# A change to a kernel

A Trainium2 kernel in raw Bass. Each change is traced through the code before it is run; then its result is given, and at the end why.

## The inputs

From the reference program:

~~~python
D_MODEL = 2048
BATCH = 1
SEQ = 512
DEPTH = 1
CHUNK = 64
MIX_WIDTH = D_MODEL
RET_WIDTH = MIX_WIDTH // 2
LRU_WIDTH = MIX_WIDTH - RET_WIDTH
RET_HEADS = 8
RET_HEAD_DIM = RET_WIDTH // RET_HEADS
LRU_BLOCKS = 8
LRU_BLOCK_DIM = LRU_WIDTH // LRU_BLOCKS
CONV_WIDTH = 4
LRU_C = 8.0
ROPE_BASE = 10000.0
PEER_HEADS = 8
PEER_QUERY_DIM = 256
PEER_HALF = PEER_QUERY_DIM // 2
N_KEYS = 128
N_EXPERTS = N_KEYS * N_KEYS
PEER_TOPK = 16
PEER_TOKEN_BLOCK = 128
IN_COLS = 4 * RET_WIDTH + 2 * LRU_WIDTH
DN_ALPHA = (2.0 * DEPTH) ** 0.25
DN_BETA = (8.0 * DEPTH) ** -0.25
LN_EPS = 1e-5
GN_EPS = 1e-6
kernel_name = "hybrid_retention_rglru_peer_deepnorm"
~~~

The reference program's inputs, by name, type and shape:

~~~text
x: float32 [1, 512, 2048]
positions: int32 [1, 512]
w_in: float32 [1, 2048, 6144]
w_out: float32 [1, 2048, 2048]
conv_w: float32 [1, 4, 1024]
conv_b: float32 [1, 1024]
w_ra: float32 [1, 8, 128, 128]
b_ra: float32 [1, 1024]
w_ri: float32 [1, 8, 128, 128]
b_ri: float32 [1, 1024]
lru_lambda: float32 [1, 1024]
ln1_g: float32 [1, 2048]
ln1_b: float32 [1, 2048]
w_pq: float32 [1, 2048, 2048]
sub_keys: float32 [1, 8, 2, 128, 128]
peer_u: float32 [1, 16384, 2048]
peer_v: float32 [1, 16384, 2048]
ln2_g: float32 [1, 2048]
ln2_b: float32 [1, 2048]
~~~

## The kernel

This version passes the check below. Parts that the changes do not touch are left out, as marked.

~~~python
from contextlib import ExitStack
import concourse.bass as bass
from concourse import mybir
F32 = mybir.dt.float32
I32 = mybir.dt.int32
U32 = mybir.dt.uint32
ALU = mybir.AluOpType
ACT = mybir.ActivationFunctionType
AX = mybir.AxisListType
P = 128
SEQ = 512
D = 2048
TT = SEQ // P
KT = D // P
HEADS = 8
CHUNK = 64
K = 16
NKEYS = 128
NW = 4
BANK = 512
COLS = 512
NG = 8
ALPHA = 2.0 ** 0.25
LN_EPS = 1e-5
GN_EPS = 1e-6
LRU_C = 8.0
NEG = -3.0e38
ROUND = 1.5 * 2.0 ** 23
U_VG, U_LRU, U_QK, U_OUT, U_PQ, U_END = 0, 16, 32, 48, 64, 80
def two_pi_parts():
    import math
    parts, rest = [], 2 * math.pi
    for n in range(4):
        step = 2.0 ** (-9 - 12 * n)
        part = float(int(rest / step)) * step if n < 3 else rest
        parts.append(part)
        rest -= part
    return parts
def build(nc, x_tok, x_t, positions, w_units, gate_w, chan, sub_t, ln1_t, ln_rows, peer_u, peer_v,
          ident_c, decay_c, freq_c, iota_c, out):
    ctx = ExitStack()
    with ctx:
        def sb(name, shape, dt=F32):
            return ctx.enter_context(nc.sbuf_tensor(name, shape, dt))
        def sem(name):
            return ctx.enter_context(nc.semaphore(name))
        big = sb("big", [P, KT * SEQ + 2 * NKEYS])
        vg = sb("vg", [P, TT, D])
        ring = sb("ring", [P, NG, D])
        h_tok = sb("h_tok", [P, TT, D])
        rows = sb("rows", [P, 2, D])
        work = sb("work", [P, 10 * BANK])
        mid = sb("mid", [P, 4 * BANK])
        ident = sb("ident", [P, P])
        iota = sb("iota", [P, K])
        chan_sb = sb("chan_sb", [P, 8, HEADS])
        c8 = sb("c8", [P, HEADS])
        small = sb("small", [P, 128])
        topk = sb("topk", [P, 200])
        gates = sb("gates", [P, 2, K])
        eidx = sb("eidx", [P, 2, K], U32)
        freq = sb("freq", [P, 1])
        ln1_col = sb("ln1_col", [P, 2, KT])
        xT = big[:, 0:KT * SEQ].rearrange("p (k t) -> p k t", k=KT)
        keys = big[:, :].rearrange("p (g n) -> p g n", n=2 * NKEYS)
        keys_by_unit = big[:, 0:KT * SEQ].rearrange("p (t m n) -> p t m n", t=TT, n=NKEYS)
        hT = vg[:, :, :].rearrange("p t d -> p (t d)").rearrange("p (k t) -> p k t", k=KT)
        mixT = ring[:, 0:4, :].rearrange("p s d -> p (s d)").rearrange("p (k t) -> p k t", k=KT)
        wslot = [ring[:, NG - NW + s, :] for s in range(NW)]
# ... lines 70 to 77 left out
        probs = work[:, 6 * BANK:10 * BANK].rearrange("p (i t) -> p i t", i=TT)
        normed = mid[:, 2 * BANK:3 * BANK].rearrange("p (c e) -> p c e", c=TT)
        qpT = [w[0], w[1]]
        diag = work[:, 0:4 * BANK].rearrange("p (j t) -> p j t", j=K)
        y_out = work[:, 4 * BANK:8 * BANK]
        s_cp, s_low = work[:, 4096:4352], work[:, 4352:4480]
        cand, cand_low = work[:, 4480:4736], work[:, 4736:4992]
        pick = mid[:, 0:256].rearrange("p (k j) -> p k j", j=K)
        pick2 = mid[:, 256:512].rearrange("p (k j) -> p k j", j=K)
        alpha_id = mid[:, 512:640]
        act_u = mid[:, 640:656]
        act_g = mid[:, 656:672]
        wgt = mid[:, 672:688]
        v1, v2 = topk[:, 0:16], topk[:, 16:32]
        i1, i2, ci = topk[:, 32:48].bitcast(U32), topk[:, 48:64].bitcast(U32), topk[:, 64:80].bitcast(U32)
        i1f, i2f = topk[:, 80:96], topk[:, 96:112]
        vs = topk[:, 112:128]
        c1, c2 = topk[:, 128:144].bitcast(U32), topk[:, 144:160].bitcast(U32)
        cf, e1 = topk[:, 160:176], topk[:, 176:192]
        ssum, rsum = topk[:, 192:193], topk[:, 193:194]
        stats = small[:, 0:96].rearrange("p (t c s) -> p t c s", t=TT, c=4)
        mv = small[:, 96:104].rearrange("p (t s) -> p t s", t=TT)
        sd, rstd = small[:, 104:108], small[:, 108:112]
# ... lines 101 to 103 left out
        psum = ctx.enter_context(nc.psum_tensor("psum", [P, 8, BANK], F32))
        def bank(n):
            return psum[:, n, :]
        x_landed = [sem(f"x_landed{n}") for n in range(4)]
        w_landed = [sem(f"w_landed{n}") for n in range(NW)]
        consts_landed = sem("consts_landed")
# ... lines 110 to 113 left out
        rows2_landed = sem("rows2_landed")
        sub_landed = sem("sub_landed")
        units_done = sem("units_done")
# ... lines 117 to 133 left out
        var_ready = sem("var_ready")
        sd_ready = sem("sd_ready")
# ... lines 136 to 140 left out
        ln1_normed = sem("ln1_normed")
        h_tr = sem("h_tr")
        h_copied = sem("h_copied")
        h_ready = sem("h_ready")
        qp_copied = sem("qp_copied")
        key_mm = sem("key_mm")
        keys_copied = sem("keys_copied")
        picked = sem("picked")
        exp_in = sem("exp_in")
        exp_out = sem("exp_out")
        g_landed = [sem(f"g_landed{n}") for n in range(NG)]
        slot_seen_free = sem("slot_seen_free")
        u_used = sem("u_used")
        v_used = sem("v_used")
        gelu_out = sem("gelu_out")
        diag_ready = sem("diag_ready")
        acc_read = sem("acc_read")
        y_ready = sem("y_ready")
        y_stored = sem("y_stored")
        y_free = sem("y_free")
        out_v = out.rearrange("b (t p) d -> (b t) p d", p=P)
        block = ctx.enter_context(nc.Block())
        @block.sync
        def _(sp):
            for s in range(NW):
                sp.dma_start(xT[:, 4 * s:4 * s + 4, :], x_t[s]).then_inc(x_landed[s], 16)
                sp.dma_start(wslot[s], w_units[s]).then_inc(w_landed[s], 16)
            with sp.Fori(1, U_END // NW) as r:
                for s in range(NW):
                    sp.wait_ge(units_done, NW * r + s + 1 - NW)
                    sp.dma_start(wslot[s], w_units[NW * r + s]).then_inc(w_landed[s], 16)
            sp.sem_inc(y_free, 1)
            with sp.Fori(0, TT) as t:
                sp.wait_ge(y_ready, t + 1)
                sp.dma_start(out_v[t], y_out).then_inc(y_stored, 16)
                sp.wait_ge(y_stored, 16 * (t + 1))
                sp.sem_inc(y_free, 1)
        @block.scalar
        def _(act):
            act.dma_start(chan_sb[:, :, :], chan).then_inc(consts_landed, 16)
            act.dma_start(freq[:, :], freq_c).then_inc(consts_landed, 16)
            act.dma_start(pos_i, positions.partition_broadcast(P)).then_inc(consts_landed, 16)
            act.dma_start(ident[:, :], ident_c).then_inc(consts_landed, 16)
            act.dma_start(iota[:, :], iota_c).then_inc(consts_landed, 16)
            act.dma_start(ln1_col[:, :, :], ln1_t).then_inc(consts_landed, 16)
            act.dma_start(decay, decay_c).then_inc(decay_landed, 16)
            act.dma_start(h_tok[:, :, :], x_tok).then_inc(tok_landed, 16)
            act.wait_ge(lam_ready, 1)
            act.activation(lam[2], lam[1], ACT.Exp, scale=-1.0).then_inc(lam_ready, 1)
# ... lines 190 to 230 left out
            def peer_q(n, p):
                act.wait_ge(units_done, U_PQ + n + 1)
                if not isinstance(n, int) or n >= 2:
                    act.wait_ge(key_mm, n - 1)
                act.activation(qpT[p], bank(p), ACT.Copy).then_inc(qp_copied, 1)
            def peer_s(n, p):
                act.wait_ge(key_mm, n + 1)
                act.activation(keys_by_unit[:, :, bass.ds(n, 1), :].rearrange("p t a n -> p t (a n)"),
                               bank(2 + p).rearrange("p (t n) -> p t n", t=TT),
                               ACT.Copy).then_inc(keys_copied, 1)
# ... lines 241 to 246 left out
                    peer_q(4 * r + m, m % 2)
                    peer_s(4 * r + m - 1, (m - 1) % 2)
            peer_s(15, 1)
            act.wait_ge(h_ready, 1)
            act.dma_start(rows[:, :, :], ln_rows[2:4].partition_broadcast(P)).then_inc(rows2_landed, 16)
            def softmax(g):
                act.wait_ge(exp_in, g + 1)
                act.activation(e1, cf, ACT.Exp, accum_out=ssum).then_inc(exp_out, 1)
            softmax(0)
            with act.Fori(0, TT) as t:
                with act.Fori(0, HEADS) as h:
                    act.wait_ge(u_used, (t * HEADS + h) * K + K)
                    act.activation(act_g, act_u, ACT.Gelu_apprx_tanh).then_inc(gelu_out, 1)
                    softmax(t * HEADS + h + 1)
                act.wait_ge(var_ready, HEADS + 2 + t)
                act.activation(sd[:, 0:1], sd[:, 0:1], ACT.Sqrt).then_inc(sd_ready, 1)
        @block.gpsimd
        def _(pool):
            for p in range(2):
                pool.dma_start(wgate[:, p, :, :], gate_w[p]).then_inc(gate_landed[p], 16)
            with pool.Fori(1, HEADS // 2) as r:
                for p in range(2):
                    pool.wait_ge(gates_mm, 2 * r + p - 1)
                    pool.dma_start(wgate[:, p, :, :], gate_w[2 * r + p]).then_inc(gate_landed[p], 16)
            def gather(slot, table, par, j):
                pool.sem_inc(slot_seen_free, 1)
                pool.indirect_dma_start(ring[:, slot, :], None, table,
                                        bass.IndirectOffsetOnAxis(eidx[:, par, j:j + 1], 0)
                                        ).then_inc(g_landed[slot], 16)
            with pool.Fori(0, TT * HEADS // 2) as r:
                for par in range(2):
                    g = 2 * r + par
                    pool.wait_ge(picked, g + 1)
                    for j in range(K):
                        s = j % NG
                        if j < NG:
                            pool.wait_ge(v_used, K * g + j + NG + 1)
                        else:
                            pool.wait_ge(u_used, K * g + j - NG + 1)
                        gather(s, peer_u, par, j)
                    for j in range(K):
                        s = j % NG
                        if j < NG:
                            pool.wait_ge(u_used, K * g + j + NG + 1)
                        else:
                            pool.wait_ge(v_used, K * g + K + j - NG + 1)
                        gather(s, peer_v, par, j)
        @block.vector
        def _(dve):
            dve.wait_ge(consts_landed, 16 * 6)
            lam_in = chan_sb[:, 7, :]
            dve.scalar_tensor_tensor(out=lam[1], in0=lam_in, scalar=-1.0, in1=lam_in, op0=ALU.mult, op1=ALU.max).then_inc(lam_ready, 1)
            dve.wait_ge(lam_ready, 2)
# ... lines 300 to 349 left out
            def conv(g, p):
                dve.wait_ge(units_done, U_LRU + 2 * g + 1)
                src = bank(4 * p)
                def tap(n):
                    return chan_sb[:, n, bass.ds(g, 1)]
                dve.tensor_scalar(xc[p], src, tap(3), tap(4), ALU.mult, ALU.add)
                for back in range(1, 4):
                    dve.drain()
                    last = dve.scalar_tensor_tensor(out=xc[p][:, back:SEQ], in0=src[:, 0:SEQ - back],
                                                    scalar=tap(3 - back), in1=xc[p][:, back:SEQ],
                                                    op0=ALU.mult, op1=ALU.add)
                last.then_inc(conv_done, 1)
# ... lines 362 to 389 left out
            def rotate(src, dst, done):
                dve.tensor_tensor(rot[0], src, cosT, ALU.mult)
                dve.tensor_tensor(rot[1][0:64], src[64:128], sinT[64:128], ALU.mult)
                dve.tensor_tensor(rot[1][64:128], src[0:64], sinT[0:64], ALU.mult)
                dve.drain()
                dve.tensor_tensor(dst, rot[0], rot[1], ALU.add).then_inc(done, 1)
                dve.drain()
            def rotate_q(h, p):
                dve.wait_ge(units_done, U_QK + 2 * h + 1)
                rotate(bank(p), qT[p], rot_q)
            def rotate_k(h, p):
                dve.wait_ge(units_done, U_QK + 2 * h + 2)
                rotate(bank(2 + p), kT[p], rot_k)
            def mask(h):
                for i in range(TT):
                    n = SEQ - P * i
                    dve.wait_ge(scores_mm, TT * h + i + 1)
                    dve.tensor_tensor(probs[:, i, 0:n], bank(4 + i % 2)[:, 0:n],
                                      decay[:, bass.ds(h, 1), 0:n].rearrange("p a t -> p (a t)"),
                                      ALU.mult).then_inc(masked, 1)
# ... lines 410 to 465 left out
            for t in range(TT):
                dve.tensor_scalar(h_tok[:, t, :], h_tok[:, t, :], mv[:, t, 0:1], rstd[:, t:t + 1],
                                  ALU.subtract, ALU.mult).then_inc(ln1_normed, 1)
            dve.wait_ge(rows_landed, 16)
            dve.wait_ge(h_tr, KT)
            for t in range(TT):
                dve.drain()
                dve.tensor_tensor(h_tok[:, t, :], h_tok[:, t, :], rows[:, 0, :], ALU.mult)
                dve.drain()
                last = dve.tensor_tensor(h_tok[:, t, :], h_tok[:, t, :], rows[:, 1, :], ALU.add)
            last.then_inc(h_ready, 1)
            def top16(vals, idx, src, low):
                dve.max(vals[:, 0:8], src)
                dve.drain()
                dve.max_index(idx[:, 0:8], vals[:, 0:8], src)
                dve.match_replace(low, vals[:, 0:8], src, NEG)
                dve.drain()
                dve.max(vals[:, 8:16], low)
                dve.drain()
                dve.max_index(idx[:, 8:16], vals[:, 8:16], low)
                dve.drain()
            def over_j(ap):
                return ap.rearrange("p (k a) -> p k a", a=1).broadcast_to([P, K, K])
            def over_k(ap):
                return ap.rearrange("p (a j) -> p a j", a=1).broadcast_to([P, K, K])
            def choose(g, par):
                dve.drain()
                dve.tensor_copy(s_cp, keys[:, bass.ds(g, 1), :].rearrange("p a n -> p (a n)"))
                dve.drain()
                top16(v1, i1, s_cp[:, 0:NKEYS], s_low)
                top16(v2, i2, s_cp[:, NKEYS:2 * NKEYS], s_low)
                dve.tensor_tensor(cand.rearrange("p (k j) -> p k j", j=K), over_j(v1), over_k(v2), ALU.add)
                dve.tensor_copy(i1f, i1)
                dve.tensor_copy(i2f, i2)
                dve.drain()
                top16(vs, ci, cand, cand_low)
                dve.tensor_scalar(c1, ci, 4, None, ALU.logical_shift_right)
                dve.tensor_scalar(c2, ci, 15, None, ALU.bitwise_and)
                dve.drain()
                dve.tensor_copy(cf, c1)
                dve.drain()
                dve.tensor_tensor(pick, over_j(cf), over_k(iota[:, :]), ALU.is_equal)
                dve.drain()
                dve.tensor_tensor(pick2, pick, over_k(i1f), ALU.mult)
                dve.drain()
                dve.tensor_reduce(e1, pick2, AX.X, ALU.add)
                dve.tensor_copy(cf, c2)
                dve.drain()
                dve.tensor_tensor(pick, over_j(cf), over_k(iota[:, :]), ALU.is_equal)
                dve.drain()
                dve.tensor_tensor(pick2, pick, over_k(i2f), ALU.mult)
                dve.drain()
                dve.tensor_reduce(cf, pick2, AX.X, ALU.add)
                dve.drain()
                dve.scalar_tensor_tensor(out=eidx[:, par, :], in0=e1, scalar=float(NKEYS), in1=cf,
                                         op0=ALU.mult, op1=ALU.add).then_inc(picked, 1)
                dve.drain()
                dve.tensor_scalar(cf, vs, vs[:, 0:1], None, ALU.subtract).then_inc(exp_in, 1)
                dve.wait_ge(exp_out, g + 1)
                dve.reciprocal(rsum, ssum)
                dve.drain()
                dve.tensor_scalar(gates[:, par, :], e1, rsum, None, ALU.mult)
                dve.drain()
            dve.wait_ge(keys_copied, 2 * HEADS)
            dve.tensor_scalar(alpha_id, ident[:, :], ALPHA, None, ALU.mult)
            dve.memset(keys[:, TT * HEADS, :], 0.0)
            dve.drain().then_inc(acc_read, 1)
            choose(0, 0)
            dve.wait_ge(rows2_landed, 16)
            with dve.Fori(0, TT) as t:
                with dve.Fori(0, HEADS // 2) as hp:
                    for par in range(2):
                        g = t * HEADS + 2 * hp + par
                        row = h_tok[:, bass.ds(t, 1), :].rearrange("p a d -> p (a d)")
                        for j in range(K):
                            s = j % NG
                            dve.wait_ge(g_landed[s], 16 * (4 * g + j // NG + 1))
                            dve.scalar_tensor_tensor(out=ring[:, s, :], in0=ring[:, s, :], scalar=1.0,
                                                     in1=row, op0=ALU.mult, op1=ALU.mult,
                                                     accum_out=act_u[:, j:j + 1]).then_inc(u_used, 1)
                        dve.wait_ge(gelu_out, g + 1)
                        dve.tensor_tensor(wgt, act_g, gates[:, par, :], ALU.mult)
                        dve.drain()
                        dve.wait_ge(v_used, K * g + K)
                        dve.tensor_tensor(diag, ident[:, :].rearrange("p (a t) -> p a t", a=1).broadcast_to([P, K, P]),
                                          wgt.rearrange("p (j a) -> p j a", a=1).broadcast_to([P, K, P]),
                                          ALU.mult).then_inc(diag_ready, 1)
                        choose(g + 1, 1 - par)
                dve.wait_ge(v_used, K * HEADS * (t + 1) + K)
                for c in range(4):
                    dve.bn_stats(stats[:, 0, c, :], bank(c))
                dve.drain()
                dve.bn_aggr(mv[:, 0, :], stats[:, 0, :, :])
                dve.drain()
                dve.tensor_scalar(sd[:, 0:1], mv[:, 0, 1:2], LN_EPS, None, ALU.add).then_inc(var_ready, 1)
                dve.wait_ge(sd_ready, HEADS + 2 + t)
                dve.reciprocal(rstd[:, 0:1], sd[:, 0:1])
                dve.drain()
                dve.wait_ge(y_free, t + 1)
                dve.tensor_scalar(y_out, psum[:, 0:4, :].rearrange("p a n -> p (a n)"), mv[:, 0, 0:1],
                                  rstd[:, 0:1], ALU.subtract, ALU.mult).then_inc(acc_read, 1)
                dve.drain()
                dve.tensor_tensor(y_out, y_out, rows[:, 0, :], ALU.mult)
                dve.drain()
                dve.tensor_tensor(y_out, y_out, rows[:, 1, :], ALU.add).then_inc(y_ready, 1)
        @block.tensor
        def _(pe):
            def stationary_unit(dst, slot, source, wait=None):
                wt = wslot[slot].rearrange("p (k n) -> p k n", n=P)
                for k in range(KT):
                    if wait is not None:
                        pe.wait_ge(wait, k + 1)
                    mm = pe.matmul(dst, wt[:, k, :], source[:, k, :], start=(k == 0), stop=(k == KT - 1))
                mm.then_inc(units_done, 1)
# ... lines 580 to 602 left out
            def lru_gates(g, p):
                pe.wait_ge(gate_landed[p], 8 * (g - p) + 16)
                pe.wait_ge(conv_done, g + 1)
                pe.matmul(bank(4 * p + 2), wgate[:, p, 0, :], xc[p], start=True, stop=True)
                pe.matmul(bank(4 * p + 3), wgate[:, p, 1, :], xc[p], start=True, stop=True).then_inc(gates_mm, 1)
            def lru_block(g, p, first):
                pe.wait_ge(w_landed[2 * p], 16 * (U_LRU // 4) + 8 * (g - p) + 16)
                if not first:
                    pe.wait_ge(lru_done, g - 1)
                stationary_unit(bank(4 * p), 2 * p, xT)
            def lru_block_gr(g, p):
                pe.wait_ge(w_landed[2 * p + 1], 16 * (U_LRU // 4) + 8 * (g - p) + 16)
                stationary_unit(bank(4 * p + 1), 2 * p + 1, xT)
# ... lines 616 to 628 left out
            def head_q(h, p, first):
                pe.wait_ge(w_landed[2 * p], 16 * (U_QK // 4) + 8 * (h - p) + 16)
                if not first:
                    pe.wait_ge(rot_q, h - 1)
                stationary_unit(bank(p), 2 * p, xT)
            def head_k(h, p, first):
                pe.wait_ge(w_landed[2 * p + 1], 16 * (U_QK // 4) + 8 * (h - p) + 16)
                if not first:
                    pe.wait_ge(rot_k, h - 1)
                stationary_unit(bank(2 + p), 2 * p + 1, xT)
            def scores(h, p, first=False):
                pe.wait_ge(rot_q, h + 1)
                pe.wait_ge(rot_k, h + 1)
                for i in range(TT):
                    if not (first and i < 2):
                        pe.wait_ge(masked, TT * h + i - 1)
                    pe.matmul(bank(4 + i % 2)[:, 0:SEQ - P * i], kT[p][:, P * i:P * i + P],
                              qT[p][:, P * i:SEQ], start=True, stop=True).then_inc(scores_mm, 1)
            def outputs(h, p):
                pe.wait_ge(masked, TT * (h + 1))
                for c in range(TT):
                    for i in range(c + 1):
                        mm = pe.matmul(bank(6 + p)[:, P * c:P * c + P], probs[:, i, P * (c - i):P * (c - i + 1)],
                                       vg[:, i, bass.ds(P * h, P)], start=(i == 0), stop=(i == c))
                mm.then_inc(o_mm, 1)
# ... lines 654 to 669 left out
            def turn_retention(q):
                if q != 2:
                    return
                for h in range(HEADS):
                    pe.wait_ge(ret_done, h + 1)
                    if h >= 3:
                        pe.wait_ge(ret_copied, h - 2)
                    for t in range(TT):
                        mm = pe.transpose(bank(4 + h % 3)[:, P * t:P * t + P],
                                          vg[:, t, 1024 + P * h:1024 + P * h + P], ident[:, :])
                    mm.then_inc(ret_tr, 1)
                pe.wait_ge(ret_copied, HEADS)
# ... lines 682 to 695 left out
            def queries(n, p, slot, r, first):
                pe.wait_ge(w_landed[slot], 16 * (U_PQ // 4 + r + 1))
                if not first:
                    pe.wait_ge(qp_copied, n - 1)
                stationary_unit(bank(p), slot, hT)
            def key_scores(n, p, first):
                pe.wait_ge(qp_copied, n + 1)
                if not first:
                    pe.wait_ge(keys_copied, n - 1)
                for t in range(TT):
                    mm = pe.matmul(bank(2 + p)[:, P * t:P * t + P], qpT[p][:, P * t:P * t + P],
                                   sub_sb[:, bass.ds(n, 1), :].rearrange("p a k -> p (a k)"),
                                   start=True, stop=True)
                mm.then_inc(key_mm, 1)
# ... lines 710 to 717 left out
                    queries(n, m % 2, m, r, False)
                    key_scores(n - 1, (m - 1) % 2, False)
            key_scores(15, 1, False)
            pe.sem_inc(v_used, K)
            with pe.Fori(0, TT) as t:
                pe.wait_ge(acc_read, t + 1)
                for c in range(4):
                    pe.matmul(bank(c), alpha_id, h_tok[:, bass.ds(t, 1), c * BANK:(c + 1) * BANK
                                                       ].rearrange("p a d -> p (a d)"),
                              start=True, stop=False, skip_group_check=True)
                with pe.Fori(0, HEADS) as h:
                    g = t * HEADS + h
                    pe.wait_ge(diag_ready, g + 1)
                    for j in range(K):
                        s = j % NG
                        pe.wait_ge(g_landed[s], 16 * (4 * g + 2 + j // NG + 1))
                        for c in range(4):
                            mm = pe.matmul(bank(c), diag[:, j, :], ring[:, s, c * BANK:(c + 1) * BANK],
                                           start=False, stop=True, skip_group_check=True)
                        mm.then_inc(v_used, 1)
_OUT_SHAPE = (1, SEQ, D)
def _constants():
    import numpy as np
    half = P // 2
    freq = (10000.0 ** (-(np.arange(half, dtype=np.float32)) / np.float32(half))).astype(np.float32)
    m = np.arange(P)[:, None]
    c = np.arange(SEQ)[None, :]
    same, later = c // CHUNK == m // CHUNK, c // CHUNK > m // CHUNK
    gap = np.where(same, np.abs(c - m), c - m).astype(np.float64)
    decay = np.zeros((P, HEADS, SEQ), np.float32)
    for h in range(HEADS):
        gamma = 1.0 - 2.0 ** (-5.0 - h)
        decay[:, h, :] = np.where(same | later, gamma ** np.maximum(gap, 0.0), 0.0) * P ** -0.5
    return {
        "ident_c": np.eye(P, dtype=np.float32),
        "decay_c": decay,
        "freq_c": np.concatenate([freq, freq])[:, None],
        "iota_c": np.tile(np.arange(K, dtype=np.float32), (P, 1)),
    }
def _stationary(wt, columns):
    return wt[:, columns].reshape(KT, P, -1, P).transpose(2, 1, 0, 3).reshape(-1, P, KT * P)
def _moving(wt, order):
    t = wt.reshape(KT, P, -1, COLS)[order]
    return t.reshape(4, 4, P, -1, COLS).transpose(3, 0, 2, 1, 4).reshape(-1, P, 4 * COLS)
def kernel(x, positions, w_in, w_out, conv_w, conv_b, w_ra, b_ra, w_ri, b_ri, lru_lambda,
# ... lines 763 to 767 left out
    def turns(a, b):
        return np.concatenate([np.r_[s + P * n:s + P * n + P] for n in range(HEADS) for s in (a, b)])
    natural = list(range(KT))
# ... lines 771 to 778 left out
        np.asarray(a)[0] for a in (conv_b, b_ra, b_ri, lru_lambda)]
    arrays = {
        "x_tok": np.ascontiguousarray(x.reshape(TT, P, D).transpose(1, 0, 2)),
        "x_t": np.ascontiguousarray(x.T.reshape(4, 4, P, SEQ).transpose(0, 2, 1, 3)),
        "positions": np.ascontiguousarray(positions),
        "w_units": np.ascontiguousarray(units),
        "gate_w": np.ascontiguousarray(np.stack([np.asarray(w_ra)[0], np.asarray(w_ri)[0]], 1)
                                       .transpose(0, 2, 1, 3)),
        "chan": np.ascontiguousarray(np.stack(per_channel).reshape(8, HEADS, P).transpose(2, 0, 1)),
        "sub_t": np.ascontiguousarray(np.asarray(sub_keys)[0].reshape(KT, NKEYS, P).transpose(2, 0, 1)),
# ... lines 789 to 796 left out
    aps = {n: nc.dram_tensor(n, a.shape, mybir.dt.from_np(a.dtype), kind="ExternalInput").ap()
           for n, a in arrays.items()}
    out = nc.dram_tensor("out", _OUT_SHAPE, F32, kind="ExternalOutput").ap()
    build(nc, out=out, **aps)
# ... lines 801 to 803 left out
~~~

## The check

Each version is built for the chip and then run in the instruction-level simulator with its race detector on. The run must end, and the outputs must be finite and agree with the reference within bounds. A version can fail by a data race, a semaphore race, a deadlock, NaN or inf, wrong values, a read of memory that it has not written, or a refusal by the build. The simulator fills memory that was never written with NaN and refuses most reads of bytes that still belong to an earlier tile.

## Change 1, to the kernel above

~~~diff
--- before.py
+++ after.py
@@ -20,13 +20,18 @@
 BANK = 512
 COLS = 512
 NG = 8
+NG1 = 4
+EXPERTS = NKEYS * NKEYS
+CHUNKS = EXPERTS // COLS
+DENSE = TT - 1
 ALPHA = 2.0 ** 0.25
 LN_EPS = 1e-5
 GN_EPS = 1e-6
 LRU_C = 8.0
 NEG = -3.0e38
 ROUND = 1.5 * 2.0 ** 23
-U_VG, U_LRU, U_QK, U_OUT, U_PQ, U_END = 0, 16, 32, 48, 64, 80
+U_VG, U_LRU, U_QK, U_OUT, U_PQ, U_PEER = 0, 16, 32, 48, 64, 80
+U_END = U_PEER + NW * CHUNKS
 def two_pi_parts():
     import math
     parts, rest = [], 2 * math.pi
@@ -36,8 +41,8 @@
         parts.append(part)
         rest -= part
     return parts
-def build(nc, x_tok, x_t, positions, w_units, gate_w, chan, sub_t, ln1_t, ln_rows, peer_u, peer_v,
-          ident_c, decay_c, freq_c, iota_c, out):
+def build(nc, x_tok, x_t, positions, w_units, u_units, gate_w, chan, sub_t, ln1_t, ln_rows, peer_u, peer_v,
+          ident_c, decay_c, freq_c, iota_c, base_c, out):
     ctx = ExitStack()
     with ctx:
         def sb(name, shape, dt=F32):
@@ -57,9 +62,8 @@
         c8 = sb("c8", [P, HEADS])
         small = sb("small", [P, 128])
         topk = sb("topk", [P, 200])
-        gates = sb("gates", [P, 2, K])
-        eidx = sb("eidx", [P, 2, K], U32)
         freq = sb("freq", [P, 1])
+        base = sb("base", [P, TT * HEADS + 1])
         ln1_col = sb("ln1_col", [P, 2, KT])
         xT = big[:, 0:KT * SEQ].rearrange("p (k t) -> p k t", k=KT)
         keys = big[:, :].rearrange("p (g n) -> p g n", n=2 * NKEYS)
@@ -78,16 +82,21 @@
         probs = work[:, 6 * BANK:10 * BANK].rearrange("p (i t) -> p i t", i=TT)
         normed = mid[:, 2 * BANK:3 * BANK].rearrange("p (c e) -> p c e", c=TT)
         qpT = [w[0], w[1]]
-        diag = work[:, 0:4 * BANK].rearrange("p (j t) -> p j t", j=K)
-        y_out = work[:, 4 * BANK:8 * BANK]
-        s_cp, s_low = work[:, 4096:4352], work[:, 4352:4480]
-        cand, cand_low = work[:, 4480:4736], work[:, 4736:4992]
+        score_st = work[:, 0:3072].rearrange("p (b t e) -> p b t e", b=2, t=DENSE)
+        s_cp, s_low = work[:, 3072:3328], work[:, 3328:3456]
+        cand, cand_low = work[:, 3456:3712], work[:, 3712:3968]
+        eidx = work[:, 3968:4496].bitcast(U32)
+        vidx = work[:, 4496:5024].bitcast(U32)
+        gates = mid[:, 768:1296]
+        acc0 = rows[:, 0, :]
+        rows2 = vg[:, 0:2, :]
         pick = mid[:, 0:256].rearrange("p (k j) -> p k j", j=K)
         pick2 = mid[:, 256:512].rearrange("p (k j) -> p k j", j=K)
-        alpha_id = mid[:, 512:640]
-        act_u = mid[:, 640:656]
-        act_g = mid[:, 656:672]
-        wgt = mid[:, 672:688]
+        act_u = mid[:, 512:544].rearrange("p (b j) -> p b j", b=2)
+        act_g = mid[:, 544:560]
+        wgt = mid[:, 560:576]
+        eidx_st = mid[:, 576:608].bitcast(U32).rearrange("p (b j) -> p b j", b=2)
+        vidx_st = mid[:, 608:640].bitcast(U32).rearrange("p (b j) -> p b j", b=2)
         v1, v2 = topk[:, 0:16], topk[:, 16:32]
         i1, i2, ci = topk[:, 32:48].bitcast(U32), topk[:, 48:64].bitcast(U32), topk[:, 64:80].bitcast(U32)
         i1f, i2f = topk[:, 80:96], topk[:, 96:112]
@@ -141,11 +150,9 @@
         ln1_normed = sem("ln1_normed")
         h_tr = sem("h_tr")
         h_copied = sem("h_copied")
-        h_ready = sem("h_ready")
         qp_copied = sem("qp_copied")
         key_mm = sem("key_mm")
         keys_copied = sem("keys_copied")
-        picked = sem("picked")
         exp_in = sem("exp_in")
         exp_out = sem("exp_out")
         g_landed = [sem(f"g_landed{n}") for n in range(NG)]
@@ -153,11 +160,16 @@
         u_used = sem("u_used")
         v_used = sem("v_used")
         gelu_out = sem("gelu_out")
-        diag_ready = sem("diag_ready")
-        acc_read = sem("acc_read")
+        score_bank_done = sem("score_bank_done")
+        score_copied = sem("score_copied")
+        score_stored = [sem("score_stored0"), sem("score_stored1")]
+        staged = sem("staged")
+        val_landed = [sem("val_landed0"), sem("val_landed1")]
+        wgt_ready = sem("wgt_ready")
         y_ready = sem("y_ready")
         y_stored = sem("y_stored")
-        y_free = sem("y_free")
+        products = nc.dram_tensor("products", (DENSE * P * EXPERTS, 1), F32, kind="Internal").ap()
+        products_v = products.rearrange("(t p e) a -> p t (e a)", t=DENSE, e=EXPERTS)
         out_v = out.rearrange("b (t p) d -> (b t) p d", p=P)
         block = ctx.enter_context(nc.Block())
         @block.sync
@@ -165,16 +177,21 @@
             for s in range(NW):
                 sp.dma_start(xT[:, 4 * s:4 * s + 4, :], x_t[s]).then_inc(x_landed[s], 16)
                 sp.dma_start(wslot[s], w_units[s]).then_inc(w_landed[s], 16)
-            with sp.Fori(1, U_END // NW) as r:
+            with sp.Fori(1, U_PEER // NW) as r:
                 for s in range(NW):
                     sp.wait_ge(units_done, NW * r + s + 1 - NW)
                     sp.dma_start(wslot[s], w_units[NW * r + s]).then_inc(w_landed[s], 16)
-            sp.sem_inc(y_free, 1)
-            with sp.Fori(0, TT) as t:
+            with sp.Fori(0, CHUNKS) as c:
+                for s in range(NW):
+                    sp.wait_ge(units_done, U_PEER + NW * c + s + 1 - NW)
+                    sp.dma_start(wslot[s], u_units[NW * c + s]).then_inc(w_landed[s], 16)
+            sp.wait_ge(y_ready, 1)
+            sp.dma_start(out_v[0], acc0).then_inc(y_stored, 16)
+            with sp.Fori(1, TT) as t:
                 sp.wait_ge(y_ready, t + 1)
-                sp.dma_start(out_v[t], y_out).then_inc(y_stored, 16)
-                sp.wait_ge(y_stored, 16 * (t + 1))
-                sp.sem_inc(y_free, 1)
+                sp.dma_start(out_v[t], h_tok[:, bass.ds(t, 1), :].rearrange("p a d -> p (a d)")
+                             ).then_inc(y_stored, 16)
+            sp.wait_ge(y_stored, 16 * TT)
         @block.scalar
         def _(act):
             act.dma_start(chan_sb[:, :, :], chan).then_inc(consts_landed, 16)
@@ -183,6 +200,7 @@
             act.dma_start(ident[:, :], ident_c).then_inc(consts_landed, 16)
             act.dma_start(iota[:, :], iota_c).then_inc(consts_landed, 16)
             act.dma_start(ln1_col[:, :, :], ln1_t).then_inc(consts_landed, 16)
+            act.dma_start(base[:, :], base_c).then_inc(consts_landed, 16)
             act.dma_start(decay, decay_c).then_inc(decay_landed, 16)
             act.dma_start(h_tok[:, :, :], x_tok).then_inc(tok_landed, 16)
             act.wait_ge(lam_ready, 1)
@@ -247,19 +265,47 @@
                     peer_q(4 * r + m, m % 2)
                     peer_s(4 * r + m - 1, (m - 1) % 2)
             peer_s(15, 1)
-            act.wait_ge(h_ready, 1)
-            act.dma_start(rows[:, :, :], ln_rows[2:4].partition_broadcast(P)).then_inc(rows2_landed, 16)
             def softmax(g):
                 act.wait_ge(exp_in, g + 1)
                 act.activation(e1, cf, ACT.Exp, accum_out=ssum).then_inc(exp_out, 1)
+            def chunk(c, b, first):
+                if not first:
+                    act.wait_ge(score_stored[b], 8 * (c - b))
+                for t in range(DENSE):
+                    act.wait_ge(score_bank_done, DENSE * c + t + 1)
+                    act.activation(score_st[:, b, t, :], bank(DENSE * b + t), ACT.Copy).then_inc(score_copied, 1)
+                act.wait_ge(score_copied, DENSE * (c + 1) + 2 * DENSE)
+                act.dma_start(products_v[:, :, bass.ds(c * COLS, COLS)], score_st[:, b, :, :]
+                              ).then_inc(score_stored[b], 16)
+            def sparse_group(h, first):
+                act.wait_ge(u_used, h * K + K)
+                act.activation(act_g, act_u[:, 0, :], ACT.Gelu_apprx_tanh).then_inc(gelu_out, 1)
+                softmax(4 * h + 1)
+                chunk(4 * h, 0, first)
+                chunk(4 * h + 1, 1, first)
+                for n in (2, 3, 4):
+                    softmax(4 * h + n)
+                chunk(4 * h + 2, 0, False)
+                chunk(4 * h + 3, 1, False)
+            act.sem_inc(score_copied, 2 * DENSE)
             softmax(0)
-            with act.Fori(0, TT) as t:
-                with act.Fori(0, HEADS) as h:
-                    act.wait_ge(u_used, (t * HEADS + h) * K + K)
-                    act.activation(act_g, act_u, ACT.Gelu_apprx_tanh).then_inc(gelu_out, 1)
-                    softmax(t * HEADS + h + 1)
+            sparse_group(0, True)
+            with act.Fori(1, HEADS) as h:
+                sparse_group(h, False)
+            act.wait_ge(units_done, U_END)
+            act.dma_start(rows2, ln_rows[2:4].partition_broadcast(P)).then_inc(rows2_landed, 16)
+            def ln2_sd(t):
                 act.wait_ge(var_ready, HEADS + 2 + t)
                 act.activation(sd[:, 0:1], sd[:, 0:1], ACT.Sqrt).then_inc(sd_ready, 1)
+            ln2_sd(0)
+            with act.Fori(1, TT) as t:
+                with act.Fori(0, HEADS // 2) as hp:
+                    for par in range(2):
+                        g = HEADS * t + 2 * hp + par
+                        act.wait_ge(val_landed[par], 16 * K * (4 * (t - 1) + hp + 1))
+                        act.wait_ge(wgt_ready, g)
+                        act.activation(act_g, act_u[:, par, :], ACT.Gelu_apprx_tanh).then_inc(gelu_out, 1)
+                ln2_sd(t)
         @block.gpsimd
         def _(pool):
             for p in range(2):
@@ -268,32 +314,40 @@
                 for p in range(2):
                     pool.wait_ge(gates_mm, 2 * r + p - 1)
                     pool.dma_start(wgate[:, p, :, :], gate_w[2 * r + p]).then_inc(gate_landed[p], 16)
-            def gather(slot, table, par, j):
+            def gather(dst, table, idx, landed):
                 pool.sem_inc(slot_seen_free, 1)
-                pool.indirect_dma_start(ring[:, slot, :], None, table,
-                                        bass.IndirectOffsetOnAxis(eidx[:, par, j:j + 1], 0)
-                                        ).then_inc(g_landed[slot], 16)
-            with pool.Fori(0, TT * HEADS // 2) as r:
+                pool.indirect_dma_start(dst, None, table, bass.IndirectOffsetOnAxis(idx, 0)
+                                        ).then_inc(landed, 16)
+            with pool.Fori(0, HEADS) as g:
+                pool.wait_ge(staged, g + 1)
+                for j in range(K):
+                    s = j % NG1
+                    if j >= NG1:
+                        pool.wait_ge(u_used, K * g + j - NG1 + 1)
+                    gather(ring[:, s, :], peer_u, eidx_st[:, 0, j:j + 1], g_landed[s])
+                for j in range(K):
+                    s = j % NG1
+                    if j < NG1:
+                        pool.wait_ge(u_used, K * g + K - NG1 + j + 1)
+                    else:
+                        pool.wait_ge(v_used, K * g + j - NG1 + 1)
+                    gather(ring[:, s, :], peer_v, eidx_st[:, 0, j:j + 1], g_landed[s])
+            for b in range(2):
+                pool.wait_ge(score_stored[b], 16 * CHUNKS // 2)
+            pool.wait_ge(units_done, U_END)
+            with pool.Fori(HEADS // 2, TT * HEADS // 2) as r:
                 for par in range(2):
                     g = 2 * r + par
-                    pool.wait_ge(picked, g + 1)
+                    pool.wait_ge(staged, g + 1)
+                    for j in range(K):
+                        gather(act_u[:, par, j:j + 1], products, vidx_st[:, par, j:j + 1], val_landed[par])
                     for j in range(K):
                         s = j % NG
-                        if j < NG:
-                            pool.wait_ge(v_used, K * g + j + NG + 1)
-                        else:
-                            pool.wait_ge(u_used, K * g + j - NG + 1)
-                        gather(s, peer_u, par, j)
-                    for j in range(K):
-                        s = j % NG
-                        if j < NG:
-                            pool.wait_ge(u_used, K * g + j + NG + 1)
-                        else:
-                            pool.wait_ge(v_used, K * g + K + j - NG + 1)
-                        gather(s, peer_v, par, j)
+                        pool.wait_ge(v_used, K * g + j - NG + 1)
+                        gather(ring[:, s, :], peer_v, eidx_st[:, par, j:j + 1], g_landed[s])
         @block.vector
         def _(dve):
-            dve.wait_ge(consts_landed, 16 * 6)
+            dve.wait_ge(consts_landed, 16 * 7)
             lam_in = chan_sb[:, 7, :]
             dve.scalar_tensor_tensor(out=lam[1], in0=lam_in, scalar=-1.0, in1=lam_in, op0=ALU.mult, op1=ALU.max).then_inc(lam_ready, 1)
             dve.wait_ge(lam_ready, 2)
@@ -472,8 +526,8 @@
                 dve.drain()
                 dve.tensor_tensor(h_tok[:, t, :], h_tok[:, t, :], rows[:, 0, :], ALU.mult)
                 dve.drain()
-                last = dve.tensor_tensor(h_tok[:, t, :], h_tok[:, t, :], rows[:, 1, :], ALU.add)
-            last.then_inc(h_ready, 1)
+                dve.tensor_tensor(h_tok[:, t, :], h_tok[:, t, :], rows[:, 1, :], ALU.add)
+            dve.drain()
             def top16(vals, idx, src, low):
                 dve.max(vals[:, 0:8], src)
                 dve.drain()
@@ -488,7 +542,7 @@
                 return ap.rearrange("p (k a) -> p k a", a=1).broadcast_to([P, K, K])
             def over_k(ap):
                 return ap.rearrange("p (a j) -> p a j", a=1).broadcast_to([P, K, K])
-            def choose(g, par):
+            def choose(g):
                 dve.drain()
                 dve.tensor_copy(s_cp, keys[:, bass.ds(g, 1), :].rearrange("p a n -> p (a n)"))
                 dve.drain()
@@ -517,57 +571,84 @@
                 dve.drain()
                 dve.tensor_reduce(cf, pick2, AX.X, ALU.add)
                 dve.drain()
-                dve.scalar_tensor_tensor(out=eidx[:, par, :], in0=e1, scalar=float(NKEYS), in1=cf,
-                                         op0=ALU.mult, op1=ALU.add).then_inc(picked, 1)
+                span = bass.ds(g * K, K)
+                dve.scalar_tensor_tensor(out=e1, in0=e1, scalar=float(NKEYS), in1=cf, op0=ALU.mult,
+                                         op1=ALU.add)
+                dve.drain()
+                dve.tensor_copy(eidx[:, span], e1)
+                dve.tensor_scalar(vidx[:, span], e1, base[:, bass.ds(g, 1)], None, ALU.add)
                 dve.drain()
                 dve.tensor_scalar(cf, vs, vs[:, 0:1], None, ALU.subtract).then_inc(exp_in, 1)
                 dve.wait_ge(exp_out, g + 1)
                 dve.reciprocal(rsum, ssum)
                 dve.drain()
-                dve.tensor_scalar(gates[:, par, :], e1, rsum, None, ALU.mult)
+                dve.tensor_scalar(gates[:, span], e1, rsum, None, ALU.mult)
                 dve.drain()
             dve.wait_ge(keys_copied, 2 * HEADS)
-            dve.tensor_scalar(alpha_id, ident[:, :], ALPHA, None, ALU.mult)
             dve.memset(keys[:, TT * HEADS, :], 0.0)
-            dve.drain().then_inc(acc_read, 1)
-            choose(0, 0)
+            choose(0)
+            dve.tensor_scalar(acc0, h_tok[:, 0, :], ALPHA, None, ALU.mult)
+            def stage(g, par):
+                dve.drain()
+                dve.tensor_copy(vidx_st[:, par, :], vidx[:, bass.ds(g * K, K)])
+                dve.tensor_copy(eidx_st[:, par, :], eidx[:, bass.ds(g * K, K)])
+                dve.drain().then_inc(staged, 1)
+            def weigh(g):
+                dve.wait_ge(gelu_out, g + 1)
+                dve.tensor_tensor(wgt, act_g, gates[:, bass.ds(g * K, K)], ALU.mult).then_inc(wgt_ready, 1)
+                dve.wait_ge(wgt_ready, g + 1)
+            def add_rows(g, acc, slots, landed):
+                for j in range(K):
+                    s = j % slots
+                    dve.wait_ge(g_landed[s], landed(s, j // slots))
+                    if j:
+                        dve.wait_ge(v_used, K * g + j)
+                    dve.scalar_tensor_tensor(out=acc, in0=ring[:, s, :], scalar=wgt[:, j:j + 1], in1=acc,
+                                             op0=ALU.mult, op1=ALU.add).then_inc(v_used, 1)
+                dve.wait_ge(v_used, K * g + K)
+            def second_ln(t, acc):
+                for c in range(4):
+                    dve.bn_stats(stats[:, 0, c, :], acc[:, c * BANK:(c + 1) * BANK])
+                dve.drain()
+                dve.bn_aggr(mv[:, 0, :], stats[:, 0, :, :])
+                dve.drain()
+                dve.tensor_scalar(sd[:, 0:1], mv[:, 0, 1:2], LN_EPS, None, ALU.add).then_inc(var_ready, 1)
+                dve.wait_ge(sd_ready, HEADS + 2 + t)
+                dve.reciprocal(rstd[:, 0:1], sd[:, 0:1])
+                dve.drain()
+                dve.tensor_scalar(acc, acc, mv[:, 0, 0:1], rstd[:, 0:1], ALU.subtract, ALU.mult)
+                dve.drain()
+                dve.tensor_tensor(acc, acc, rows2[:, 0, :], ALU.mult)
+                dve.drain()
+                dve.tensor_tensor(acc, acc, rows2[:, 1, :], ALU.add).then_inc(y_ready, 1)
+            with dve.Fori(0, HEADS) as g:
+                stage(g, 0)
+                for j in range(K):
+                    s = j % NG1
+                    dve.wait_ge(g_landed[s], 16 * (8 * g + j // NG1 + 1))
+                    dve.scalar_tensor_tensor(out=ring[:, s, :], in0=ring[:, s, :], scalar=1.0,
+                                             in1=h_tok[:, 0, :], op0=ALU.mult, op1=ALU.mult,
+                                             accum_out=act_u[:, 0, j:j + 1]).then_inc(u_used, 1)
+                choose(4 * g + 1)
+                weigh(g)
+                add_rows(g, acc0, NG1, lambda s, n: 16 * (8 * g + 4 + n + 1))
+                for n in (2, 3, 4):
+                    choose(4 * g + n)
+            stage(HEADS, 0)
             dve.wait_ge(rows2_landed, 16)
-            with dve.Fori(0, TT) as t:
+            second_ln(0, acc0)
+            with dve.Fori(1, TT) as t:
+                acc = h_tok[:, bass.ds(t, 1), :].rearrange("p a d -> p (a d)")
+                dve.tensor_scalar(acc, acc, ALPHA, None, ALU.mult)
+                dve.drain()
                 with dve.Fori(0, HEADS // 2) as hp:
                     for par in range(2):
                         g = t * HEADS + 2 * hp + par
-                        row = h_tok[:, bass.ds(t, 1), :].rearrange("p a d -> p (a d)")
-                        for j in range(K):
-                            s = j % NG
-                            dve.wait_ge(g_landed[s], 16 * (4 * g + j // NG + 1))
-                            dve.scalar_tensor_tensor(out=ring[:, s, :], in0=ring[:, s, :], scalar=1.0,
-                                                     in1=row, op0=ALU.mult, op1=ALU.mult,
-                                                     accum_out=act_u[:, j:j + 1]).then_inc(u_used, 1)
-                        dve.wait_ge(gelu_out, g + 1)
-                        dve.tensor_tensor(wgt, act_g, gates[:, par, :], ALU.mult)
-                        dve.drain()
-                        dve.wait_ge(v_used, K * g + K)
-                        dve.tensor_tensor(diag, ident[:, :].rearrange("p (a t) -> p a t", a=1).broadcast_to([P, K, P]),
-                                          wgt.rearrange("p (j a) -> p j a", a=1).broadcast_to([P, K, P]),
-                                          ALU.mult).then_inc(diag_ready, 1)
-                        choose(g + 1, 1 - par)
-                dve.wait_ge(v_used, K * HEADS * (t + 1) + K)
-                for c in range(4):
-                    dve.bn_stats(stats[:, 0, c, :], bank(c))
-                dve.drain()
-                dve.bn_aggr(mv[:, 0, :], stats[:, 0, :, :])
-                dve.drain()
-                dve.tensor_scalar(sd[:, 0:1], mv[:, 0, 1:2], LN_EPS, None, ALU.add).then_inc(var_ready, 1)
-                dve.wait_ge(sd_ready, HEADS + 2 + t)
-                dve.reciprocal(rstd[:, 0:1], sd[:, 0:1])
-                dve.drain()
-                dve.wait_ge(y_free, t + 1)
-                dve.tensor_scalar(y_out, psum[:, 0:4, :].rearrange("p a n -> p (a n)"), mv[:, 0, 0:1],
-                                  rstd[:, 0:1], ALU.subtract, ALU.mult).then_inc(acc_read, 1)
-                dve.drain()
-                dve.tensor_tensor(y_out, y_out, rows[:, 0, :], ALU.mult)
-                dve.drain()
-                dve.tensor_tensor(y_out, y_out, rows[:, 1, :], ALU.add).then_inc(y_ready, 1)
+                        stage(g + 1, 1 - par)
+                        weigh(g)
+                        add_rows(g, acc, NG, lambda s, n: (16 * 8 * HEADS if s < NG1 else 0)
+                                 + 16 * (2 * (g - HEADS) + n + 1))
+                second_ln(t, acc)
         @block.tensor
         def _(pe):
             def stationary_unit(dst, slot, source, wait=None):
@@ -718,23 +799,24 @@
                     queries(n, m % 2, m, r, False)
                     key_scores(n - 1, (m - 1) % 2, False)
             key_scores(15, 1, False)
-            pe.sem_inc(v_used, K)
-            with pe.Fori(0, TT) as t:
-                pe.wait_ge(acc_read, t + 1)
-                for c in range(4):
-                    pe.matmul(bank(c), alpha_id, h_tok[:, bass.ds(t, 1), c * BANK:(c + 1) * BANK
-                                                       ].rearrange("p a d -> p (a d)"),
-                              start=True, stop=False, skip_group_check=True)
-                with pe.Fori(0, HEADS) as h:
-                    g = t * HEADS + h
-                    pe.wait_ge(diag_ready, g + 1)
-                    for j in range(K):
-                        s = j % NG
-                        pe.wait_ge(g_landed[s], 16 * (4 * g + 2 + j // NG + 1))
-                        for c in range(4):
-                            mm = pe.matmul(bank(c), diag[:, j, :], ring[:, s, c * BANK:(c + 1) * BANK],
-                                           start=False, stop=True, skip_group_check=True)
-                        mm.then_inc(v_used, 1)
+            with pe.Fori(0, CHUNKS // 2) as r:
+                for b in range(2):
+                    c = 2 * r + b
+                    for q in range(4):
+                        pe.wait_ge(w_landed[q], 16 * (U_PEER // NW + c + 1))
+                        ut = wslot[q].rearrange("p (k n) -> p k n", n=COLS)
+                        for t in range(DENSE):
+                            if q == 0:
+                                pe.wait_ge(score_copied, DENSE * c + t + 1)
+                            for k in range(4):
+                                mm = pe.matmul(bank(DENSE * b + t), hT[:, 4 * q + k, P * (t + 1):P * (t + 2)],
+                                               ut[:, k, :], start=(q == 0 and k == 0), stop=(q == 3 and k == 3))
+                            if q == 3:
+                                mm.then_inc(score_bank_done, 1)
+                        if q < 3:
+                            mm.then_inc(units_done, 1)
+                        else:
+                            pe.drain().then_inc(units_done, 1)
 _OUT_SHAPE = (1, SEQ, D)
 def _constants():
     import numpy as np
@@ -752,6 +834,8 @@
         "ident_c": np.eye(P, dtype=np.float32),
         "decay_c": decay,
         "freq_c": np.concatenate([freq, freq])[:, None],
+        "base_c": ((np.clip(np.arange(TT * HEADS + 1) // HEADS - 1, 0, DENSE - 1) * P)[None, :]
+                   + np.arange(P)[:, None]).astype(np.float32) * EXPERTS,
         "iota_c": np.tile(np.arange(K, dtype=np.float32), (P, 1)),
     }
 def _stationary(wt, columns):
@@ -782,6 +866,7 @@
         "x_t": np.ascontiguousarray(x.T.reshape(4, 4, P, SEQ).transpose(0, 2, 1, 3)),
         "positions": np.ascontiguousarray(positions),
         "w_units": np.ascontiguousarray(units),
+        "u_units": np.ascontiguousarray(_moving(np.asarray(peer_u)[0].T, natural)),
         "gate_w": np.ascontiguousarray(np.stack([np.asarray(w_ra)[0], np.asarray(w_ri)[0]], 1)
                                        .transpose(0, 2, 1, 3)),
         "chan": np.ascontiguousarray(np.stack(per_channel).reshape(8, HEADS, P).transpose(2, 0, 1)),
~~~

### Trace

1. Hunks in order, no judgement.
- Constants: NG1=4, EXPERTS=16384, CHUNKS=32, DENSE=3, U_PEER=80, U_END=208.
- Buffers: `gates` and `eidx` move into `mid`/`work`; new `base`, `score_st`, `vidx`, `eidx_st`, `vidx_st`; `acc0` in `rows`, `rows2` in `vg[:, 0:2, :]`.
- Semaphores: `h_ready`, `picked`, `diag_ready`, `acc_read`, `y_free` go; score, staging and value semaphores come; DRAM `products`.
- sp: streams `u_units` into ring slots 4 to 7; stores `acc0` and `h_tok` rows.
- act: seventh constant DMA; `chunk`, `sparse_group`, credit on `score_copied`, later rows2 load.
- pool: tile 0 gathers u and v on 4 slots; tiles 1 to 3 gather products and v.
- dve: `choose` run ahead, accumulation in SBUF, second norm.
- pe: expert chunks on banks 0 to 5 replace the alpha and diag matmuls.
- host: `base_c`, `u_units`.

2. Layout. `score_st` is 2*3*512=3072 floats of `work`; `s_cp` 3072:3328, `s_low` to 3456, `cand` to 3712, `cand_low` to 3968, `eidx` to 4496, `vidx` to 5024, under 5120. In `mid`, act_u 512:544, act_g to 560, wgt to 576, the two staging arrays to 640, gates 768:1296 = 33*16. No overlap. SBUF loses 64 floats and gains 33.

3. Groups. `choose(0)`, then 4g+1 to 4g+4 for g=0..7, ends at 32; `keys`, `base`, `eidx` and `gates` all hold 33 groups, and group 32 is zeroed by the memset. `base` is at most 383*16384, so index plus base stays below 2^23 and fp32 is exact. For t=1, g//8-1=0, matching dense tile 0 = tokens 128 to 255, and PE reads `P * (t + 1)`. `_moving` gives unit 4c+q with rows 4q..4q+3, as `hT[:, 4*q+k` uses.

4. Weight stream. Chunk 0, slot s waits units_done 77+s, exactly the end of unit 76+s, its previous user; chunk 31, slot 3 waits 204, the end of chunk 30. PE waits 16*(20+c+1): 336 first, 832 last. The fourth quarter signals by `pe.drain().then_inc(units_done, 1)` because its matmul carries `score_bank_done`. The counts agree.

5. Ring reuse in tile 0. u row j>=4 waits u_used 16g+j-3; v row j<4 waits 16g+13+j, the u row 12+j in that slot; later v rows wait v_used 16g+j-3. The start of g+1 is held by `staged`, issued after `add_rows(g)`. Can group 8 overwrite slot 0 before row 12 of group 7 is used, as its wait is only 121? `pool.wait_ge(staged, g + 1)` needs 9, and `stage(HEADS, 0)` follows `dve.wait_ge(v_used, K * g + K)`, so that is closed. Slots 4 to 7 are held by units_done 208.

6. Landing counts. Tile 0 gives each of slots 0 to 3 eight DMAs per group, 1024 in all; the lambda adds 1024 for s<4 only. Dense j and j+8 give 2 per group. Several gathers share `val_landed[par]`, but the wait is for the full sum: 256 first, 3072 last. Group g+2 cannot start before `weigh(g)`, since its `staged` value is raised in body g+1. No partial sum is accepted.

7. Staging and gelu. `eidx_st[par]` is rewritten by stage(g+2) after all v rows of g landed; `vidx_st[par]` after gelu g, which waited for all values. act rewrites act_g after `wgt_ready` g. wgt is rewritten after v_used 16(g+1).

8. Scores. act copies wait `score_bank_done` 3c+t+1. `score_stored[b]` wants 8*(c-b): 16 at c=2 and c=3, 240 at c=30, matching earlier stores. Each store waits score_copied 3(c+1)+6, its own copies' completion. Pool reads `products` after 256 on both semaphores, so every store has landed.

9. Softmax order. act does gelu h, softmax 4h+1, two chunks, three softmaxes, two chunks; DVE asks 4g+1 before `weigh(g)` and the other three after. Chunks need only PE and sp. No cycle appears.

10. Second norm. `rows2` overwrites hT after units_done 208. `acc` updates wait v_used between rows, and the end wait covers the last. acc0 is written after the drained norm. Row stores wait y_ready.

11. First use of the PSUM banks. Removed waits: PE used to start on banks 0 to 3 after `acc_read`, which DVE raised after `dve.wait_ge(keys_copied, 2 * HEADS)`. PE now waits only `score_copied` 3c+t+1. Chunk 0 writes banks 0, 1, 2 and chunk 1 writes 3, 4, 5; values 1 to 6 are all met by `act.sem_inc(score_copied, 2 * DENSE)`. Who last read those banks? `peer_q(14)` and `peer_q(15)` read banks 0 and 1; PE waited qp_copied 16 in `key_scores(15)`, so those are ordered. `peer_s(14)` reads bank 2 and `peer_s(15)` bank 3, each raising `keys_copied`. PE's last wait on it is n-1=14 in `key_scores(15)`, covering units 0 to 13 only.

12. Does the credit itself order these reads? It stands after `peer_s(15, 1)` in act's program, with no drain and no wait on keys_copied between. The Trainium skill's PSUM page classes semaphore operations as sequencer instructions, for which earlier work need only be dispatched, and says an increment on a trailing one is no completion signal. act's wait for key_mm 16 does not help: key_scores(15) needs peer_q(15), which precedes peer_s(14). w_landed for chunk 0 depends on units_done alone. So no printed line orders the ACT read of bank 2 before PE's write at c=0, t=2, nor bank 3's read before c=1, t=0. In time PE first runs eight 512-column matmuls on banks 0 and 1, so values would likely survive; the ordering is absent all the same.

13. Remaining places. The single printed wait on `consts_landed` became 16*7; any in left-out lines cannot be judged. `y_stored` ends at 64. Operands of the new instructions are SBUF on DVE, SBUF and DRAM on pool, PSUM only for PE and act.

14. Weighing. Layout, counts, indices and slot reuse hold. The one gap is the credit that replaced a completion chain: PE writing banks 2 and 3 against ACT's copies out of them. If the simulator lets an act semaphore instruction follow earlier activations' completion, the version passes; by the stated rule it does not. The forecast is a data race on PSUM, with moderate confidence.

Verdict before the run: it fails with a data race (chance of passing: 46 in 100).

### Result

The version failed with a data race.

~~~text
PsumBankConflict: PSUM bank conflict (core 0): PE WRITE(psum) and the earlier Activation READ(psum) both use PSUM bank 2, partitions 0-31, and nothing orders them: the earlier instruction is Activation instruction #134 and engine PE is only synchronized with Activation instructions through #133.
Prior Instruction I-453 : ACT Activation out=[dt.float32@big_set:R[Activation_tmp_451][[8448, 128], [2048, 4], [1, 128]]] in=[dt.float32@psum_set+1024:[[4096, 128], [1, 512]], 0, 1, 0] func=ActivationFunctionType.Copy  update:S[keys_copied]++1
Current Instruction I-4039 :  PE Matmult wait:S[score_copied]>=R[PE_tmp_4036] out=[dt.float32@psum_set+1024:[[4096, 128], [1, 512]]] in=[dt.float32@ring_set+8192:[[16384, 128], [1, 512]], dt.float32@vg_set+384:[[8192, 128], [1, 128]]] start_tensor_calc=True stop_tensor_calc=False tile_size=(128, 128) tile_position=(0, 0) 
~~~

## Trying a fix

Steps 11 and 12 found this fault: instruction #134 updates `keys_copied` while reading bank 2, so it is `peer_s(14)`, and PE knows ACT only through #133. PE must wait `keys_copied` 16, which also covers `peer_s(15)` and bank 3.

~~~diff
--- before.py
+++ after.py
@@ -800,4 +800,5 @@
                     key_scores(n - 1, (m - 1) % 2, False)
             key_scores(15, 1, False)
+            pe.wait_ge(keys_copied, 2 * HEADS)
             with pe.Fori(0, CHUNKS // 2) as r:
                 for b in range(2):
~~~

The sixteenth `keys_copied` is raised by the completion of `peer_s(15)`, so PE writes banks 2 and 3 only after both copies. ACT reaches it from `key_mm` 16, which PE has already issued, so no cycle appears, and no count changes. What remains is a second fault hidden behind the first: banks 4 and 5, whose earlier users rest partly on left-out lines, or the later gathers and accumulations, which have not been shown to run clean. Their printed counts agree. Chance of passing: 77 in 100.

The patched version passed the check.

The pass confirms that the added wait closes the fault in the simulator, though the patched version was not run on a chip. The patch cures it with a completion count. Standing before the loop, it also holds chunk 0's eight matmuls of q=0 on banks 0 and 1, which need no copy by `peer_s`, so that possible overlap with the last copies is given up. The hidden faults that the forecast feared on banks 4 and 5 and in the later gathers did not appear.

## Why change 1 failed

The rule is that a starting credit does not by itself show that its engine's earlier instructions have completed. The PSUM page of the Trainium skill adds why: an increment by a sequencer instruction may fire once earlier work is dispatched.

In the original kernel, PE waited for `acc_read`, which DVE raised after all sixteen `keys_copied` increments. The change removed that chain.

On a chip, simultaneous access to one bank and quadrant raises `PSUM_COLLISION`. Eight 512-column matmuls on banks 0 and 1 come first, so an actual overlap is doubtful: not run.

The trace in hindsight. Steps 11 and 12 decided it, and both hold: PE's last wait covers units 0 to 13 only, and the credit carries no completion. The result settles the doubt in step 14: the checker does not take the act credit as completion of earlier activations. Bank 3, also named in step 12, is not in the message, but the same repair line covers it. The patched version keeps the layout, counts and slot waits of steps 2 to 10 unchanged. Step 13 left hidden `consts_landed` waits open, and the pass shows that none of them fails the check.

To carry over. When a change replaces a semaphore chain into a PSUM bank with a starting credit, check that the new writer still waits, directly or through a chain of waits, for the completion of the other engines' last accesses to the bank. An increment by a sequencer instruction such as `sem_inc` that merely stands later in such an engine's program, with no drain or wait for that completion before it, does not supply this.
